# A change to a kernel

A Trainium2 kernel in raw Bass. Each change is traced through the code before it is run; then its result is given, and at the end why.

## The inputs

From the reference program:

~~~python
D_MODEL = 1024
BATCH = 1
SEQ = 512
DEPTH = 2
GRID_W = 64
CTX_LEN = 256
N_EVEN = (DEPTH + 1) // 2
N_ODD = DEPTH // 2
FOURIER_GROUPS = 4
FOURIER_DIM = 128
FOURIER_WIDTH = FOURIER_GROUPS * FOURIER_DIM
NA_HEADS = 8
NA_HEAD_DIM = 64
NA_WIDTH = NA_HEADS * NA_HEAD_DIM
NA_KH_MAX = 8
NA_KW = 16
AB_IN = FOURIER_WIDTH + 3 * NA_WIDTH
AB_OUT = FOURIER_WIDTH + NA_WIDTH
DIFF_HEADS = 8
DIFF_HEAD_DIM = 64
DIFF_V_DIM = 2 * DIFF_HEAD_DIM
DIFF_QK_WIDTH = DIFF_HEADS * 2 * DIFF_HEAD_DIM
DIFF_V_WIDTH = DIFF_HEADS * DIFF_V_DIM
ROPE_THETA = 10000.0
Q_BLOCK = 128
MLP_HIDDEN = 4 * D_MODEL
NORM_EPS = 1e-6
SUBLN_EPS = 1e-5
NEG_INF = -1e30
kernel_name = 'hybrid_fourier_natten_diffattn_dit'
_drawn_inputs = setup_inputs
def setup_inputs(seed: int = 0) -> dict:
    key = jax.random.key(seed)
    ks = jax.random.split(key, 22)
    D = D_MODEL
    def nrm(k, shape, scale):
        return jax.random.normal(k, shape, jnp.float32) * scale
    return {
        'x': nrm(ks[0], (BATCH, SEQ, D), 1.0),
        'c': nrm(ks[1], (BATCH, D), 1.0),
        'ctx': nrm(ks[2], (BATCH, CTX_LEN, D), 1.0),
        'c_ctx': nrm(ks[3], (D,), 1.0),
        'w_mod': nrm(ks[4], (DEPTH, D, 6 * D), 0.5 * D ** -0.5),
        'b_mod': nrm(ks[5], (DEPTH, 6 * D), 0.02),
        'norm_mix_g': 1.0 + nrm(ks[6], (DEPTH, D), 0.02),
        'norm_mlp_g': 1.0 + nrm(ks[7], (DEPTH, D), 0.02),
        'w_mlp_in': nrm(ks[8], (DEPTH, D, MLP_HIDDEN), D ** -0.5),
        'w_mlp_out': nrm(ks[9], (DEPTH, MLP_HIDDEN, D), MLP_HIDDEN ** -0.5),
        'w_in_ab': nrm(ks[10], (N_EVEN, D, AB_IN), D ** -0.5),
        'w_out_ab': nrm(ks[11], (N_EVEN, AB_OUT, D), AB_OUT ** -0.5),
        'na_rpb': nrm(ks[12], (N_EVEN, NA_HEADS, 2 * NA_KH_MAX - 1, 2 * NA_KW - 1), 0.1),
        'w_qkv_diff': nrm(ks[13], (N_ODD, D, 2 * DIFF_QK_WIDTH + DIFF_V_WIDTH), D ** -0.5),
        'w_out_diff': nrm(ks[14], (N_ODD, DIFF_V_WIDTH, D), DIFF_V_WIDTH ** -0.5),
        'diff_lq1': nrm(ks[15], (N_ODD, DIFF_HEAD_DIM), 0.1),
        'diff_lk1': nrm(ks[16], (N_ODD, DIFF_HEAD_DIM), 0.1),
        'diff_lq2': nrm(ks[17], (N_ODD, DIFF_HEAD_DIM), 0.1),
        'diff_lk2': nrm(ks[18], (N_ODD, DIFF_HEAD_DIM), 0.1),
        'diff_subln_g': 1.0 + nrm(ks[19], (N_ODD, DIFF_V_DIM), 0.02),
        'final_norm_g': 1.0 + nrm(ks[20], (D,), 0.02),
    }
def setup_inputs(seed=0):
    import zlib
    import numpy as np
    out = dict(_drawn_inputs(seed))
    spreads = {}
    factors = {'norm_mix_g': 8.0,
     'norm_mlp_g': 4.524,
     'na_rpb': 8.0,
     'diff_lq1': 6.785,
     'diff_lk1': 8.0,
     'diff_lq2': 7.208,
     'diff_lk2': 200.0,
     'diff_subln_g': 200.0,
     'final_norm_g': 25.963}
    for name, (base, spread) in spreads.items():
        noise = np.random.default_rng([zlib.crc32(name.encode()), seed]).standard_normal(out[name].shape)
        drawn = base * np.exp(spread * noise) if base else spread * noise
        out[name] = jnp.asarray(drawn.astype(out[name].dtype))
    for name, factor in factors.items():
        out[name] = (out[name] * factor).astype(out[name].dtype)
    return out
~~~

## The kernel

This version passes the check below. Parts that the changes do not touch are left out, as marked.

~~~python
from contextlib import ExitStack, contextmanager
import numpy as np
import concourse.bass as bass
from concourse import mybir
F32 = mybir.dt.float32
F32R = mybir.dt.float32r
ALU = mybir.AluOpType
ACT = mybir.ActivationFunctionType
AX = mybir.AxisListType
P = 128
D = 1024
KT = D // P
LAT, CTX = 512, 256
TOK = LAT + CTX
NT = TOK // P
ROWS, COLS = 8, 64
HEADS, HD = 8, 64
HID_BLOCKS = 4
# ... lines 19 to 25 stand in the diff
    FIRST[_name] = UNITS
    UNITS += _n
SLOTS = 4
AHEAD = 3
WINDOW = [0, 64, 192, 256]
VARIANT = [0, 1, 1, 2]
# ... lines 32 to 40 left out
NTILES = HPAIRS * NT
class Steps:
    def __init__(self, eng, sem):
        self.eng, self.sem, self.n = eng, sem, 0
# ... lines 45 to 49 left out
    def loop(self, count, per):
        base = self.n
        with self.eng.Fori(0, count) as i:
            self.n = base + i * per
            yield i
        self.n = base + count * per
def build(nc, t):
    ctx = ExitStack()
    with ctx:
        base = 16512
        def at(name, shape, dt, offset):
            return nc.alloc_sbuf_tensor_at(name, shape, dt, offset=offset)
        size = lambda *shape: int(np.prod(shape)) * 4
# ... lines 63 to 76 left out
        w_hi = at("w_hi", [P, SLOTS, 1024], F32R, whi_at)
        w_lo = at("w_lo", [P, SLOTS, 1024], F32R, wlo_at)
# ... lines 79 to 120 left out
        diag = at("diag", [P, NT, P], F32, scr + size(5, TOK))
        assert scr + size(6, TOK) <= mod_at
        q0 = at("q0", [P, 4, TOK], F32, x_at)
        k0 = at("k0", [P, 4, TOK], F32, x_at + size(4, TOK))
        f_hi = at("f_hi", [P, 4, TOK], F32R, rest)
        f_lo = at("f_lo", [P, 4, TOK], F32R, rest + size(4, TOK))
        y_hi, y_lo = f_hi, f_lo
# ... lines 128 to 133 stand in the diff
        v0s = at("v0s", [P, 3, 512], F32, u_at + size(NT, 512))
        pr_at = u_at + size(NT + 3, 512)
        prob0 = at("prob0", [P, 4, 512], F32, pr_at)
        pt0 = at("pt0", [P, 4, 512], F32, pr_at + size(4, 512))
        bias_at = pr_at + size(8, 512) + size(256)
        bias = at("bias", [P, 2, 2, 3, 256], F32, bias_at)
# ... lines 140 to 163 left out
        v1 = at("v1", [P, NT, D], F32, rest + size(HEADS, LAT + TOK))
# ... lines 165 to 194 left out
        ps = ctx.enter_context(nc.psum_tensor("ps", [P, 8, 512], F32))
        ones = ones_r[:].bitcast(F32)
        def sem(name):
            return ctx.enter_context(nc.semaphore(name))
# ... lines 199 to 205 left out
        lo_made = sem("lo_made")
        unit_done = sem("unit_done")
# ... lines 208 to 242 left out
        dsteps = sem("dsteps")
        f_hi_s = sem("f_hi_s")
        f_out = sem("f_out")
        qk_out = sem("qk_out")
        dft_hi_s = sem("dft_hi_s")
# ... lines 248 to 253 stand in the diff
        v0_out = sem("v0_out")
        bias_ok = sem("bias_ok")
        qh_made = sem("qh_made")
        kh_made = sem("kh_made")
        ql_made = sem("ql_made")
        kl_made = sem("kl_made")
# ... lines 260 to 306 left out
        raw_in = [sem(f"raw_in{i}") for i in range(SLOTS)]
# ... lines 308 to 327 left out
        def keys(t_):
            return [slice(LAT, TOK)] if t_ >= 4 else [slice(WINDOW[t_], WINDOW[t_] + 256), slice(LAT, TOK)]
        def span(g):
            return 512 if g % NT < 4 else 256
# ... lines 332 to 339 left out
        def xa(layer, b, i):
            return 40 * layer + 8 + 8 * b + i
        def ha(layer, b, i):
            return 32 * layer + 8 * b + i
        both = ((0, 0, LAT), (1, LAT, CTX))
# ... lines 345 to 350 stand in the diff
        PAIRS = LAT // 256
        def parts(n):
            return [(xl, 0, slice(0, LAT))] + ([(xc, 1, slice(LAT, TOK))] if n == TOK else [])
        ADDED = {1: 0, 2: 32, 3: 40, 4: 72}
        SPLIT = [6, 4, 4, 4, 4]
        WHOLE = [sum(SPLIT[:i]) for i in range(5)]
        HALF = [sum(KT - s for s in SPLIT[:i]) for i in range(5)]
        def part(i, j):
            if i < 3:
                return (xl, 0, slice(0, LAT), slice(0, LAT)) if j == 0 else (xc, 1, slice(0, CTX), slice(LAT, TOK))
            half = slice(256 * j, 256 * j + 256)
            return xl, 0, half, half
# ... lines 363 to 366 left out
        def f_pair(i):
            return 3 if i == 3 else pair_of(FIRST["f"] + i, i, True)
        block = ctx.enter_context(nc.Block())
        @block.sync
        def _(sp):
            def load_half_mod(m):
                i = mod_slot(m)[0]
                for j in range(2):
                    sl = slice(4 * j, 4 * j + 4)
                    sp.dma_start(mod_w[i][:, sl], t["w_mod"][chunk_of(m)][:, sl]).then_inc(big_in[i][j], 16)
# ... lines 377 to 382 left out
            def load_unit(u, s, first=False):
                if not first:
                    sp.wait_ge(lo_made, u - (SLOTS - 1))
                src = t["units"][bass.ds(u, 1)].rearrange("o p n -> p (o n)")
                sp.dma_start(raw[:, s], src).then_inc(raw_in[s], 16)
            def load_mod(b, j, k):
                sp.wait_ge(mod_used, 24 * b + 8 * j + k + 1)
                src = t["w_mod"][bass.ds(mod_chunk(b, j), 1), :, k, :].rearrange("o p n -> p (o n)")
                sp.dma_start(mod_ring[:, k % RING], src).then_inc(mod_in[k % RING], 16)
# ... lines 392 to 407 left out
            def load_early(m, j):
                sp.wait_ge(early_used, 2 * (m - 5) + j + 1)
                sl = slice(4 * j, 4 * j + 4)
                sp.dma_start(mod_w[2][:, sl], t["w_mod"][m][:, sl]).then_inc(big_in[2][j], 16)
            for u in range(FIRST["out0"]):
                load_unit(u + SLOTS, u % SLOTS)
                if u == FIRST["v0"]:
                    sp.wait_ge(unit_done, FIRST["v0"])
# ... lines 416 to 424 left out
            for j in range(3):
                sp.wait_ge(v0_out, j + 2)
                sp.dma_start(v0s[0:64, j], v0[64:128, j]).then_inc(shift_in[j], 16)
                sp.dma_start(v0s[64:128, j], v0[0:64, j + 1]).then_inc(shift_in[j], 16)
# ... lines 429 to 453 left out
            sp.dma_start(cosb[:], t["cos"]).then_inc(table_in, 16)
            sp.dma_start(sinb[:], t["sin"]).then_inc(table_in, 16)
# ... lines 456 to 477 left out
        def _(pool):
            def low(u, s, pieces=1):
                pool.wait_ge(hi_made, u + 1)
                for p in range(pieces):
                    sl = slice(p * (1024 // pieces), (p + 1) * (1024 // pieces))
                    ins = nc.gpsimd.tensor_tensor(w_lo[:, s, sl], raw[:, s, sl], w_hi[:, s, sl].bitcast(F32),
                                                  op=ALU.subtract)
                ins.then_inc(lo_made, 1)
# ... lines 486 to 488 left out
            def norm(i, nxt):
                if i:
                    low(nxt + AHEAD, (nxt + AHEAD) % SLOTS, 4)
                tok = part(i, 1)[3]
                for k in range(KT):
# ... lines 494 to 498 left out
                    nc.gpsimd.tensor_tensor(h_lo[:, k, tok], tmp_b[:, k % 2, tok], h_hi[:, k, tok].bitcast(F32),
                                            op=ALU.subtract).then_inc(h_made, 1)
# ... lines 501 to 533 left out
            def out_low(j):
                hp, sl = j // 3, slice(256 * (j % 3), 256 * (j % 3) + 256)
# ... lines 536 to 585 left out
            def out_square(m):
                pool.wait_ge(o1, m + 1)
                sl = slice(256 * (m % 2), 256 * (m % 2) + 256)
# ... lines 589 to 617 left out
        def _(act):
            def high(u, s, n):
                act.wait_ge(raw_in[s], n)
                if not isinstance(u, int) or u >= SLOTS:
                    act.wait_ge(unit_done, u - (SLOTS - 1))
                nc.scalar.activation(w_hi[:, s], raw[:, s], ACT.Copy).then_inc(hi_made, 1)
            def high_u(u):
                high(u, u % SLOTS, 16 * (u // SLOTS + 1))
# ... lines 626 to 637 left out
            def squares_part(i, m, j):
                x, _, cols, tok = part(i, j)
# ... lines 640 to 647 left out
                nc.scalar.activation(tmp_b[:, m % 2, tok], x[:, m, cols], ACT.Square).then_inc(sqp_made[j], 1)
            def norm_root(i, j):
                c = slice(part(i, j)[3].start // P, part(i, j)[3].stop // P)
                act.wait_ge(norm_sum, 2 * i + j + 1)
                nc.scalar.activation(stat[:, 40 + c.start:40 + c.stop], ps[:, 6 + j, 0:width(c)],
                                     ACT.Sqrt, bias=eps_c[:, 0:1], scale=1.0 / D).then_inc(norm_sqrt, 1)
            def h_high(i, j, k):
                _, v, _, tok = part(i, j)
                shift = gate(i // 2, 3 * (i % 2), v, k)
                act.wait_ge(t_made, step(i, j, k) + 1)
                if i == 1 and j == 0 and k == 4:
                    act.wait_ge(unit_done, FIRST["mlp0"])
# ... lines 660 to 663 left out
                nc.scalar.activation(h_hi[:, k, tok], tmp_a[:, k % 2, tok], ACT.Identity, bias=shift).then_inc(hh_made, 1)
# ... lines 665 to 687 left out
            def last_tail():
# ... lines 689 to 698 left out
                nc.scalar.activation(rows_last[:], ps[:, 7, 0:256], ACT.Copy).then_inc(rows_copied, 1)
            def mlp(layer):
                u0 = FIRST[f"mlp{layer}"]
                def blk(b, first, last):
                    for i in range(12 if last else 16):
# ... lines 704 to 706 left out
                        if i < 8:
                            act.wait_ge(unit_done, u + 16 * b + 1)
# ... lines 709 to 730 left out
            def half_rows(m):
                bank = mod_banks(m)[0]
# ... lines 733 to 735 left out
                nc.scalar.activation(mod_acc[:, m % 2], ps[:, bank], ACT.Copy).then_inc(half_out, 1)
# ... lines 737 to 749 left out
            high_u(0)
            half_rows(1)
            high_u(1)
            high_u(2)
# ... lines 754 to 761 left out
            high_u(3)
            for j in range(2):
                for k in range(4, KT):
                    h_high(0, j, k)
            for i in range(4):
                u = FIRST["f"] + i
# ... lines 768 to 775 stand in the diff
            act.wait_ge(table_in, 16)
            nc.scalar.activation(dft_hi[:], dft_raw[:], ACT.Copy).then_inc(dft_hi_s, 1)
            for name, dst, scale in (("q0", q0, -1.0 / 8), ("k0", k0, 1.0)):
                for i in range(4):
                    u = FIRST[name] + i
                    high_u(u + AHEAD)
                    act.wait_ge(unit_done, u + 1)
                    for bank, c0, n in even:
                        ins = nc.scalar.activation(dst[:, i, c0:c0 + n], ps[:, 2 * (u % 2) + bank, 0:n],
                                                   ACT.Copy, scale=scale)
                    ins.then_inc(qk_out, 1)
                    if u in (5, 7, 9):
# ... lines 788 to 806 stand in the diff
                if hp == 1:
                    act.wait_ge(unit_done, FIRST["out0"])
                nc.scalar.activation(q_hi[hp][:], q0[:, hp], ACT.Copy).then_inc(qh_made, 1)
            def keys_high(hp):
                nc.scalar.activation(k_hi[hp][:], k0[:, hp], ACT.Copy).then_inc(kh_made, 1)
            def bias_high(hp, v):
# ... lines 813 to 815 left out
                for i in range(2):
                    nc.scalar.activation(bias_hi[i][v][:], bias[:, hp % 2, i, v], ACT.Copy).then_inc(bh_made, 1)
# ... lines 818 to 824 left out
            def spread_rows(j):
# ... lines 826 to 828 left out
                nc.scalar.activation(o0_raw[j % 2][:], ps[:, 6 + j % 2, 256:512], ACT.Copy).then_inc(rows_out, 1)
            def out_high(j):
                act.wait_ge(od_made, j + 1)
                nc.scalar.activation(o0_hi[:, j // 3, 256 * (j % 3):256 * (j % 3) + 256], o0_raw[j % 2][:],
                                     ACT.Copy).then_inc(oh_made, 1)
            act.wait_ge(mod_done, PE_MODS)
            nc.scalar.activation(ident_r[:], ident[:], ACT.Copy).then_inc(ident_ok, 1)
# ... lines 836 to 842 left out
            act.wait_ge(unit_done, FIRST["out0"])
            for n in range(NT):
                nc.scalar.activation(v0[:, n], ps[:, V0_BANK[n]], ACT.Copy).then_inc(v0_out, 1)
# ... lines 846 to 871 left out
            for i in range(16):
# ... lines 873 to 875 left out
                if i < 8:
                    act.wait_ge(unit_done, u + 1)
                    nc.scalar.activation(k1[:, i, LAT:TOK], ps[:, 2 * (i % 3) + 1, 0:CTX], ACT.Copy).then_inc(kc_out, 1)
            def keys_high1(h):
                nc.scalar.activation(akh[h % 2][:], k1[:, h], ACT.Copy).then_inc(kh1, 1)
            for j in range(2):
                for i in range(4 - j):
                    high_u(FIRST["v1"] + 4 * j + i + AHEAD)
                if j == 0:
                    act.wait_ge(rope_done, 1)
                    act.wait_ge(unit_done, FIRST["v1"] + 4)
                    for n in range(NT):
                        nc.scalar.activation(v1[:, n, 0:512], ps[:, V1_BANK[0][n]], ACT.Copy).then_inc(v1_out, 1)
            nc.scalar.activation(stat[:, 62:63], eps_c[:, 0:1], ACT.Exp)
            act.wait_ge(unit_done, FIRST["v1"] + 6)
# ... lines 891 to 893 left out
            for n in range(0, NT, 2):
                act.wait_ge(v1_full, n + 1)
                nc.scalar.activation(v1[:, n, 512:D], ps[:, V1_BANK[1][n]], ACT.Copy).then_inc(v1_out, 1)
            def turned1(n, j):
# ... lines 898 to 901 left out
                nc.scalar.activation(aturn[m % 2][:, 3 * j:3 * j + 3, P * (n % 2):P * (n % 2) + P],
                                     turn_ps.rearrange("p (c q) -> p c q", c=3), ACT.Copy).then_inc(th1, 1)
            def out_copy(m):
                act.wait_ge(pv1, m + 1)
                nc.scalar.activation(o_raw[:, m // 2, 256 * (m % 2):256 * (m % 2) + 256], out_ps,
                                     ACT.Copy).then_inc(o1, 1)
# ... lines 908 to 919 left out
            def head_high(h):
                act.wait_ge(sub_t, h + 1)
                nc.scalar.activation(o1_hi[:, h], sub_x[:, h % 2], ACT.Copy, scale=subg[:, 1:2]).then_inc(sub_hi, 1)
# ... lines 923 to 955 left out
        def _(dve):
            st = Steps(dve, dsteps)
            V = nc.vector
            tt = V.tensor_tensor
# ... lines 960 to 995 left out
            def extract(b, j, vs, m=None):
                if m is None:
                    bank, buf = 4, mod_acc
                    dve.wait_ge(mod_rows, 4 + 3 * b + j + 1)
                    m = mod_chunk(b, j)
                else:
                    bank, buf = 6, early_acc[m % 2]
# ... lines 1003 to 1031 left out
            def sum_part(i, m, j):
                tok = part(i, j)[3]
# ... lines 1034 to 1038 left out
            def norm_root(i, j):
                c0, c1 = part(i, j)[3].start // P, part(i, j)[3].stop // P
# ... lines 1041 to 1045 left out
            def add_part(i, m, j):
                x, v, cols, _ = part(i, j)
# ... lines 1048 to 1057 left out
            def t_part(i, j, k):
                x, v, cols, tok = part(i, j)
# ... lines 1060 to 1065 left out
            def h_low(i, k):
                _, v, _, tok = part(i, 0)
# ... lines 1068 to 1124 left out
            def result(j, k):
                cols = part(4, j)[2]
                V.scalar_tensor_tensor(out=out_t[:, k, cols], in0=xl[:, k, cols], scalar=gains[:, 4, k:k + 1],
                                       in1=ps[:, 6 + j, 0:width(cols)], op0=ALU.mult, op1=ALU.mult).then_inc(out_made, 1)
            def last_tail():
                tail(4)
                sum_part(4, 5, 1)
                dve.wait_ge(lo_made, UNITS)
# ... lines 1133 to 1145 left out
            def add_x(layer, units, par, i, m, count):
                dve.wait_ge(unit_done, units)
# ... lines 1148 to 1157 left out
            def hidden(layer, b, i):
# ... lines 1159 to 1167 left out
                tt(hid_lo[:, i, 0:n], tmp_b[:, i % 2, 0:n], hid_hi[:, i, 0:n].bitcast(F32),
                   op=ALU.subtract).then_inc(hid_made, 1)
# ... lines 1170 to 1203 left out
            st.wait(V.tensor_scalar(ctmp[:], ctmp[:], 1.0, None, ALU.add))
            st.wait(V.reciprocal(ctmp[:], ctmp[:]))
            st.wait(tt(cact[:], cond[:], ctmp[:], op=ALU.mult))
            V.tensor_copy(cact_wide[:, :, 0:2], cact[:]).then_inc(cact_ok, 1)
            def half_add(m):
                dve.wait_ge(half_turned, half_index(m) + 1)
                c = chunk_of(m)
                tt(mods[:, c], ps[:, mod_banks(m)[1], 0:8].rearrange("p (c v) -> p v c", v=2),
                   b_mod[:, c].unsqueeze(1).broadcast_to([P, 2, 4]), op=ALU.add).then_inc(mod_done, 1)
            dve.wait_ge(x_in, 32)
            tt(ssum[:, 0:LAT], xl[:, 0], xl[:, 0], op=ALU.mult).then_inc(sq_made, 1)
            tt(ssum[:, LAT:TOK], xc[:, 0], xc[:, 0], op=ALU.mult).then_inc(sq_summed, 1)
# ... lines 1216 to 1219 left out
            tt(lam_t[0:HD, 0:2], lam[:, :, 0], lam[:, :, 1], op=ALU.mult).then_inc(lam_ok, 1)
            V.tensor_reduce(group_sum[:], ident[:].rearrange("p (g v) -> p v g", g=4)[:, 0:2], AX.X, ALU.add).then_inc(group_ok, 1)
# ... lines 1222 to 1229 left out
            st.wait(V.scalar_tensor_tensor(out=lam_t[:, 4:5], in0=lam_t[:, 3:4], scalar=LAM_INIT,
                                           in1=lam_t[:, 2:3], op0=ALU.subtract, op1=ALU.subtract))
# ... lines 1232 to 1234 left out
            scales(0, (0,))
            first_norm(0)
            half_add(2)
            half_add(3)
            scales(0, (1,))
            first_norm(1)
# ... lines 1241 to 1249 stand in the diff
                f_low(i)
            early_steps(4, range(4, KT))
            f_low(3)
            early_split(4)
            early_steps(5, range(2))
            dve.wait_ge(dft_hi_s, 1)
            tt(dft_lo[:], dft_raw[:], dft_hi[:].bitcast(F32), op=ALU.subtract).then_inc(dft_lo_s, 1)
            dve.wait_ge(dft_lo_s, 1)
            early_steps(5, (2, 3))
            for m in (5, 6, 7):
                half_add(m + 3)
                extract(0, 0, 2, m - 1)
                early_steps(m, range(4, KT))
                early_split(m)
                if m < 7:
# ... lines 1265 to 1284 stand in the diff
                V.tensor_reduce(stat[:, c:c + 1], ps[:, c, 0:span(g)], AX.X, ALU.min).then_inc(m_made, 1)
            def inverse(g):
                dve.wait_ge(e_made, 2 * g + 2)
                if g >= 4:
                    dve.wait_ge(pv_made, g - 3)
# ... lines 1290 to 1296 left out
            def out_scaled(j):
                dve.wait_ge(rows_out, j + 1)
                tt(o0_raw[j % 2][:], ps[:, 6 + j % 2, 0:256], o0_raw[j % 2][:], op=ALU.mult).then_inc(od_made, 1)
# ... lines 1300 to 1310 left out
            for i in range(4):
                u = FIRST["out0"] + i
# ... lines 1313 to 1323 left out
            for i in range(16):
                u = FIRST["k1"] + i
                src = ps[:, 2 * (i % 3), 0:LAT]
                dst = k1[:, i, 0:LAT] if i < 8 else q1[:, i - 8]
                f = 1.0 if i < 8 else -1.0 / 8
                dve.wait_ge(unit_done, u + 1)
                st.wait(V.stream_shuffle(rt[:, 0], src, swap))
# ... lines 1331 to 1334 left out
                st.wait(tt(dst, rt[:, 1], rt[:, 2], op=ALU.add))
            dve.sem_inc(rope_done, 1)
            for n in range(1, NT, 2):
                if n < NT - 1:
                    dve.wait_ge(v1_full, n + 1)
                else:
                    dve.wait_ge(unit_done, FIRST["out1"])
                V.tensor_copy(v1[:, n, 512:D], ps[:, V1_BANK[1][n]]).then_inc(v1_dve, 1)
# ... lines 1343 to 1353 left out
            def combine(n):
                d = 29 + 2 * (n % 3)
                V.scalar_tensor_tensor(out=aprob[:, n % 3, 0], in0=aprob[:, n % 3, 1], scalar=stat[:, d:d + 1],
                                       in1=aprob[:, n % 3, 0], op0=ALU.mult, op1=ALU.add).then_inc(a1, 1)
# ... lines 1358 to 1375 left out
            def head_scales(g):
# ... lines 1377 to 1379 left out
                tt(sub_rl[:, g], sub_r[:, 1, g], sub_rh[:, g].bitcast(F32), op=ALU.subtract).then_inc(sub_rec, 1)
            head_scales(0)
            for h in range(HEADS + 1):
                if h == 5:
                    head_scales(1)
                if h < HEADS:
# ... lines 1386 to 1388 left out
                    tt(sub_x[:, h % 2], o_raw[:, h], ps[:, 4 + h % 2], op=ALU.mult).then_inc(sub_t, 1)
                if h >= 1:
                    dve.wait_ge(sub_hi, h)
                    V.scalar_tensor_tensor(out=o1_lo[:, h - 1], in0=sub_x[:, (h - 1) % 2], scalar=subg[:, 1:2],
                                           in1=o1_hi[:, h - 1].bitcast(F32), op0=ALU.mult,
                                           op1=ALU.subtract).then_inc(sub_lo, 1)
# ... lines 1395 to 1404 left out
        def _(pe):
            mm = nc.tensor.matmul
            def three(out, a, b, start, stop, last=None):
                mm(out, a[0], b[1], start=start, stop=False)
                mm(out, a[1], b[0], start=False, stop=False)
                return mm(out, a[0], b[0], start=False, stop=stop)
            def unit(u, s, par, hi, lo, chunks, k_wait=None):
                pe.wait_ge(lo_made, u + 1)
# ... lines 1413 to 1419 left out
                ins.then_inc(unit_done, 1)
            def unit_pair(u, s, par, hi, lo, chunks, second_free, k_wait):
                order = [(0, 0), (0, 1), (1, 0), (1, 1)] + [(j, k) for k in range(2, 6) for j in range(2)]
                for j, k in order + [(0, 6), (0, 7), (1, 6), (1, 7)]:
                    if k == 0:
                        if j:
                            second_free()
                        pe.wait_ge(lo_made, u + j + 1)
# ... lines 1428 to 1444 left out
            def norm_sums(i, j):
                tok = part(i, j)[3]
# ... lines 1447 to 1451 left out
            def norm_spread(i, j):
                tok = part(i, j)[3]
# ... lines 1454 to 1456 left out
            def tail(i, u, hi, lo, after_first=None):
                def half(m, j):
                    s, tok = (u + m) % SLOTS, part(i, j)[3]
# ... lines 1460 to 1483 left out
            def first_three(i, u, pairs):
                order = [(0, 0), (0, 1), (1, 0), (1, 1), (0, 2), (1, 2), (0, 3), (1, 3)]
# ... lines 1486 to 1488 left out
                for p in range(2):
                    tok = part(i, p)[3]
                    bank, col = (p, 0) if i < 3 else (0, tok.start)
# ... lines 1492 to 1509 left out
            def head_three(p, steps):
                tok = part(0, p)[3]
                for j, k in steps:
                    u = FIRST["f"] + j
                    if p == 0 and k == 0:
                        pe.wait_ge(lo_made, u + 1)
# ... lines 1516 to 1519 left out
                    if p and k == KT - 1:
                        ins.then_inc(unit_done, 1)
            def values(u, j, start, stop, banks_free=None, order=range(NT), banks=V_BANK, full=None):
                s = u % SLOTS
                pe.wait_ge(lo_made, u + 1)
                for n in order:
                    if banks_free:
                        banks_free(n)
                    for kk in range(2):
                        k = 2 * j + kk
                        ins = three(ps[:, banks[n]], (h_hi[:, k, P * n:P * n + P], h_lo[:, k, P * n:P * n + P]),
                                    (w_hi[:, s, 512 * kk:512 * kk + 512], w_lo[:, s, 512 * kk:512 * kk + 512]),
                                    start and kk == 0, stop and kk == 1)
                    if full and n < NT - 1:
                        ins.then_inc(full, 1)
                ins.then_inc(unit_done, 1)
# ... lines 1536 to 1642 left out
            for i in range(12):
# ... lines 1644 to 1646 left out
                elif i >= 6:
                    pe.wait_ge(qk_out, i - 5)
                if i < 3:
                    continue
                unit(u, u % SLOTS, f_pair(i) if i == 3 else u % 2, *h_t, even)
                if i == 4:
                    half_turn(8)
                elif i in (6, 8, 10):
# ... lines 1655 to 1657 left out
                if i in (5, 6, 8, 10):
                    early_mm(2 + i // 2)
                if i == 3:
                    pe.wait_ge(f_out, 3)
                    half_mm(8)
                elif i in (5, 7, 9):
# ... lines 1664 to 1712 stand in the diff
                    pe.wait_ge(ql_made, hp + 1)
                    pe.wait_ge(kl_made, hp + 1)
                if g >= 2:
                    pe.wait_ge(e_made, 2 * (g - 2) + 2)
                elif g == 1:
                    pe.wait_ge(v0_out, 4)
                tok = slice(P * t_, P * t_ + P)
# ... lines 1720 to 1726 left out
                for j, ks in enumerate(keys(t_)):
                    for n, (a, b) in enumerate(((q_lo, k_hi), (q_hi, k_lo), (q_hi, k_hi))):
                        for i in range(2):
                            ins = mm(ps[:, 2 * (g % 2) + i, 256 * j:256 * j + 256], a[hp][64 * i:64 * i + 64, tok],
# ... lines 1731 to 1743 left out
            def weigh(g):
# ... lines 1745 to 1747 left out
                if g == 0:
                    pe.wait_ge(v0_out, NT)
# ... lines 1750 to 1756 left out
                lat = {0: (v0[:, 0], v0[:, 1]), 1: (v0s[:, 0], v0s[:, 1]), 2: (v0s[:, 1], v0s[:, 2]),
                       3: (v0[:, 2], v0[:, 3])}
                vs = (lat[t_] if t_ < 4 else ()) + (v0[:, 4], v0[:, 5])
                c0 = P * (g % 2)
# ... lines 1761 to 1810 left out
            def scores1(n):
# ... lines 1812 to 1817 left out
                elif n == 0:
                    pe.wait_ge(v1_out, NT + 1)
                else:
                    pe.wait_ge(v1_out, NT + 2)
                    pe.wait_ge(v1_dve, 2)
                tok = slice(P * (n % 4), P * (n % 4) + P)
# ... lines 1824 to 1842 left out
            def turn1(n, j):
# ... lines 1844 to 1847 left out
                else:
                    pe.wait_ge(v1_out, NT + 3)
# ... lines 1850 to 1922 left out
            unit_pair(u, u % SLOTS, u % 2, *o_t, both[:1], lambda: None, head_wait)
            for i in range(2, 4):
                u = FIRST["out1"] + i
                pe.wait_ge(x_added, 40 + i - 1)
                unit(u, u % SLOTS, u % 2, *o_t, both[:1])
# ... lines 1928 to 1930 left out
def _order():
    t = np.arange(LAT)
    return (t % ROWS) * COLS + t // ROWS
def _stationary(w):
    n = w.shape[1] // P
    return w.reshape(KT, P, n, P).transpose(2, 1, 0, 3).reshape(n, P, D)
def _moving(w):
    n = w.shape[1] // 512
    return w.reshape(4, 2, P, n, 512).transpose(3, 0, 2, 1, 4).reshape(4 * n, P, D)
def _mlp(w_in, w_out):
    u = []
    for b in range(HID_BLOCKS):
        u += [_stationary(w_in[:, D * b:D * b + D]), _stationary(w_out[D * b:D * b + D])]
    return u
def _dft(n, order, scale):
    a = 2 * np.pi * (np.outer(order, order) % n) / n
# ... lines 1947 to 1955 stand in the diff
    freq = np.float32(10000.0) ** (-np.arange(nf, dtype=np.float32) / np.float32(nf))
    ang = np.zeros((P, LAT), np.float32)
    sign = np.zeros((P, 1), np.float32)
    for p in range(P):
        pos = order // COLS if p % 64 < 32 else order % COLS
        ang[p] = pos.astype(np.float32) * freq[p % nf]
        sign[p] = -1.0 if p % 32 < nf else 1.0
    cos = np.cos(ang.astype(np.float64)).astype(np.float32)
    sin = (np.sin(ang.astype(np.float64)) * sign).astype(np.float32)
    mask = np.zeros((P, 3, 32), np.float32)
    for v, qt in ((0, 0), (1, 1), (2, 3)):
        col = 16 * qt + np.arange(P) // ROWS
        start = np.clip(col - 8, 0, COLS - 16)
        key = WINDOW[qt] // ROWS + np.arange(32)
        ok = (key[None] >= start[:, None]) & (key[None] < start[:, None] + 16)
        mask[:, v] = np.where(ok, 0.0, -NEG)
    oneh = np.zeros((P, HEADS - 1, 32), np.float32)
# ... lines 1973 to 1975 left out
    return units, dict(dft128=dft128, cos=cos, sin=sin, mask=mask, ident=np.eye(P, dtype=np.float32),
                       oneh=oneh)
def _bias(rpb):
    q = np.arange(P)
    k = np.arange(256)
    out = []
    for v, qt in ((0, 0), (1, 1), (2, 3)):
        qc, qr = 16 * qt + q // ROWS, q % ROWS
        kc, kr = WINDOW[qt] // ROWS + k // ROWS, k % ROWS
        dr = kr[None] - qr[:, None] + 7
        dc = np.clip(kc[None] - qc[:, None], -15, 15) + 15
        out.append(rpb[:, dr, dc])
    return np.stack(out, axis=2)
# ... lines 1989 to 1991 left out
def _layout(i):
    order = _order()
    tables, d = _tables()
    w_ab, w_qkv = i["w_in_ab"][0], i["w_qkv_diff"][0]
    units = ([_stationary(w_ab[:, :1536])] + [tables] + [_moving(w_ab[:, 1536:])] + [_stationary(i["w_out_ab"][0])]
# ... lines 1997 to 2025 left out
~~~

## The check

Each version is built for the chip and then run in the instruction-level simulator with its race detector on. The run must end, and the outputs must be finite and agree with the reference within bounds. A version can fail by a data race, a semaphore race, a deadlock, NaN or inf, wrong values, a read of memory that it has not written, or a refusal by the build. The simulator fills memory that was never written with NaN and refuses most reads of bytes that still belong to an earlier tile.

## Change 1, to the kernel above

~~~diff
--- before.py
+++ after.py
@@ -19,7 +19,7 @@
 EPS, SUB_EPS = 1e-6, 1e-5
 LAM_INIT = 0.8 - 0.6 * float(np.exp(-0.3))
 NEG = -1e30
-STAGES = [("f", 4), ("q0", 4), ("k0", 4), ("dft", 5), ("v0", 4), ("out0", 8), ("mlp0", 64),
+STAGES = [("f", 4), ("q0", 4), ("k0", 4), ("dft", 3), ("v0", 4), ("out0", 8), ("mlp0", 64),
           ("k1", 8), ("q1", 8), ("v1", 8), ("out1", 8), ("mlp1", 64)]
 FIRST, UNITS = {}, 0
 for _name, _n in STAGES:
@@ -128,6 +128,7 @@
         u_at = rest + 2 * size(4, TOK)
         u_hi = at("u_hi", [P, NT, 4, 256], F32R, u_at)
         u_lo = at("u_lo", [P, NT, 4, 256], F32R, u_at + size(NT, 4, 256))
+        u_sum = at("u_sum", [P, NT, 4, 256], F32, u_at + size(NT, 4, 256))
         dft_raw = at("dft_raw", [P, 256], F32, mod_at)
         assert u_at + 2 * size(NT, 4, 256) <= mod_at + size(RING, 512)
         v0 = at("v0", [P, NT, 512], F32, u_at)
@@ -248,6 +249,8 @@
         dft_lo_s = sem("dft_lo_s")
         u_mm = sem("u_mm")
         u_hi_s = sem("u_hi_s")
+        u_copy_s = sem("u_copy_s")
+        u_sum_s = sem("u_sum_s")
         u_lo_s = sem("u_lo_s")
         y_hi_s = sem("y_hi_s")
         y_lo_s = sem("y_lo_s")
@@ -345,6 +348,25 @@
         EVEN = TOK // 2
         even = ((0, 0, EVEN), (1, EVEN, EVEN))
         V_BANK = [0, 1, 2, 3, 6, 7]
+        def fold(p):
+            return p // 2, p % 2
+        def f_parts(i):
+            for bank, c0, n in both if i < 3 else even:
+                lat = max(0, min(LAT, c0 + n) - c0)
+                if lat:
+                    yield bank, 0, lat, (lambda buf, c0=c0, n=lat: buf[:, i, 0:LAT].rearrange(
+                        "p (s q r) -> p q s r", s=2, r=4)[:, c0 // ROWS:(c0 + n) // ROWS])
+                if lat < n:
+                    yield bank, lat, n - lat, lambda buf, c0=c0 + lat, n=n - lat: buf[:, i, c0:c0 + n]
+        def f_ps(i, bank, c0, n):
+            src = ps[:, 2 * f_pair(i) + bank, c0:c0 + n]
+            return src.rearrange("p (q s r) -> p q s r", s=2, r=4) if bank == 0 or c0 == 0 and i == 3 else src
+        def u_pair(buf, n, g):
+            return buf[:, n, 2 * g:2 * g + 2].rearrange("p g c -> p (g c)")
+        def y_half(buf, g, e):
+            return buf[:, g, 0:LAT].rearrange("p (c two r) -> p c two r", two=2, r=ROWS)[:, :, e]
+        def y_ps(g, e):
+            return ps[:, 2 * e + g // 2, 256 * (g % 2):256 * (g % 2) + 256].rearrange("p (c r) -> p c r", r=ROWS)
         V0_BANK = [4, 5, 2, 3, 6, 7]
         V1_BANK = [V_BANK, [2, 3, 4, 5, 6, 7]]
         NORM_TOK = [TOK, TOK, TOK, LAT, LAT]
@@ -768,8 +790,8 @@
                 if i:
                     high_u(u + AHEAD)
                 act.wait_ge(unit_done, u + 1)
-                for bank, c0, n in both if i < 3 else even:
-                    ins = nc.scalar.activation(f_hi[:, i, c0:c0 + n], ps[:, 2 * f_pair(i) + bank, 0:n], ACT.Copy)
+                for bank, c0, n, cols in f_parts(i):
+                    ins = nc.scalar.activation(cols(f_hi), f_ps(i, bank, c0, n), ACT.Copy)
                 ins.then_inc(f_hi_s, 1)
                 if i == 3:
                     half_rows(8)
@@ -788,19 +810,31 @@
                         half_rows((u + 13) // 2)
             act.wait_ge(dft_lo_s, 1)
             act.wait_ge(mod_done, PE_MODS)
-            for n in range(2 * NT):
-                act.wait_ge(u_mm, n + 1)
-                nc.scalar.activation(u_hi[:, n // 2, 2 * (n % 2):2 * (n % 2) + 2].rearrange("p g c -> p (g c)"),
-                                     ps[:, V_BANK[n % 6]], ACT.Copy).then_inc(u_hi_s, 1)
-            for i in range(5):
-                high_u(FIRST["dft"] + i + AHEAD)
-            for g in range(4):
-                act.wait_ge(unit_done, FIRST["dft"] + 4)
-                nc.scalar.activation(y_hi[:, g, 0:LAT], ps[:, g], ACT.Copy).then_inc(y_hi_s, 1)
+            for m in range(4):
+                act.wait_ge(u_mm, m + 1)
+                nc.scalar.activation(u_pair(u_hi, 4 + m // 2, m % 2), ps[:, V_BANK[m]], ACT.Copy).then_inc(u_hi_s, 1)
+            for p in range(5):
+                if p < 4:
+                    g, half = fold(p)
+                    act.wait_ge(u_mm, 5 + 2 * p)
+                    nc.scalar.activation(u_pair(u_sum, 2 * half + 1, g), ps[:, V_BANK[(4 + 2 * p) % 6]],
+                                         ACT.Copy).then_inc(u_copy_s, 1)
+                if p:
+                    g, half = fold(p - 1)
+                    for e in range(2):
+                        act.wait_ge(u_sum_s, 2 * p - 1 + e)
+                        nc.scalar.activation(u_pair(u_hi, 2 * half + e, g), u_pair(u_sum, 2 * half + e, g),
+                                             ACT.Copy).then_inc(u_hi_s, 1)
+            high_u(FIRST["dft"] + AHEAD)
             for g in range(2):
-                act.wait_ge(unit_done, FIRST["dft"] + 5)
+                act.wait_ge(unit_done, FIRST["dft"] + 1)
                 nc.scalar.activation(y_hi[:, 2 * g:2 * g + 2, LAT:TOK],
-                                     ps[:, 6 + g].rearrange("p (g c) -> p g c", g=2), ACT.Copy).then_inc(y_hi_s, 1)
+                                     ps[:, 4 + g].rearrange("p (g c) -> p g c", g=2), ACT.Copy).then_inc(y_hi_s, 1)
+            for e in range(2):
+                high_u(FIRST["dft"] + 1 + e + AHEAD)
+                for g in range(4):
+                    act.wait_ge(unit_done, FIRST["dft"] + 2 + e)
+                    nc.scalar.activation(y_half(y_hi, g, e), y_ps(g, e), ACT.Copy).then_inc(y_hi_s, 1)
             for i in range(2):
                 high_u(FIRST["v0"] + i + AHEAD)
             def queries_high(hp):
@@ -1241,9 +1275,8 @@
             def f_low(i):
                 u = FIRST["f"] + i
                 dve.wait_ge(f_hi_s, i + 1)
-                for bank, c0, n in both if i < 3 else even:
-                    ins = tt(f_lo[:, i, c0:c0 + n], ps[:, 2 * f_pair(i) + bank, 0:n],
-                             f_hi[:, i, c0:c0 + n].bitcast(F32), op=ALU.subtract)
+                for bank, c0, n, cols in f_parts(i):
+                    ins = tt(cols(f_lo), f_ps(i, bank, c0, n), cols(f_hi).bitcast(F32), op=ALU.subtract)
                 ins.then_inc(f_out, 1)
             early_steps(4, range(4))
             for i in range(3):
@@ -1265,20 +1298,35 @@
                     early_steps(m + 1, range(4))
             half_add(11)
             extract(0, 0, 2, 7)
-            for n in range(2 * NT):
-                sl = slice(2 * (n % 2), 2 * (n % 2) + 2)
-                dve.wait_ge(u_hi_s, n + 1)
-                tt(u_lo[:, n // 2, sl].rearrange("p g c -> p (g c)"), ps[:, V_BANK[n % 6]],
-                   u_hi[:, n // 2, sl].rearrange("p g c -> p (g c)").bitcast(F32), op=ALU.subtract).then_inc(u_lo_s, 1)
+            for m in range(4):
+                dve.wait_ge(u_hi_s, m + 1)
+                tt(u_pair(u_lo, 4 + m // 2, m % 2), ps[:, V_BANK[m]], u_pair(u_hi, 4 + m // 2, m % 2).bitcast(F32),
+                   op=ALU.subtract).then_inc(u_lo_s, 1)
+            for p in range(5):
+                if p < 4:
+                    g, half = fold(p)
+                    dve.wait_ge(u_copy_s, p + 1)
+                    dve.wait_ge(u_mm, 6 + 2 * p)
+                    for e in range(2):
+                        tt(u_pair(u_sum, 2 * half + e, g), u_pair(u_sum, 2 * half + 1, g), ps[:, V_BANK[(5 + 2 * p) % 6]],
+                           op=ALU.subtract if e else ALU.add).then_inc(u_sum_s, 1)
+                if p:
+                    g, half = fold(p - 1)
+                    for e in range(2):
+                        dve.wait_ge(u_hi_s, 3 + 2 * p + e)
+                        tt(u_pair(u_lo, 2 * half + e, g), u_pair(u_sum, 2 * half + e, g),
+                           u_pair(u_hi, 2 * half + e, g).bitcast(F32), op=ALU.subtract).then_inc(u_lo_s, 1)
             scales(1)
-            for g in range(4):
-                dve.wait_ge(y_hi_s, g + 1)
-                tt(y_lo[:, g, 0:LAT], ps[:, g], y_hi[:, g, 0:LAT].bitcast(F32), op=ALU.subtract).then_inc(y_lo_s, 1)
             for g in range(2):
-                dve.wait_ge(y_hi_s, 5 + g)
+                dve.wait_ge(y_hi_s, 1 + g)
                 sl = slice(2 * g, 2 * g + 2)
-                tt(y_lo[:, sl, LAT:TOK], ps[:, 6 + g].rearrange("p (g c) -> p g c", g=2),
+                tt(y_lo[:, sl, LAT:TOK], ps[:, 4 + g].rearrange("p (g c) -> p g c", g=2),
                    y_hi[:, sl, LAT:TOK].bitcast(F32), op=ALU.subtract).then_inc(y_lo_s, 1)
+            for e in range(2):
+                for g in range(4):
+                    dve.wait_ge(y_hi_s, 3 + 4 * e + (g | 1))
+                    tt(y_half(y_lo, g, e), y_ps(g, e), y_half(y_hi, g, e).bitcast(F32),
+                       op=ALU.subtract).then_inc(y_lo_s, 1)
             def least(g, i):
                 dve.wait_ge(s_made, 2 * g + i + 1)
                 c = 2 * (g % 2) + i
@@ -1664,49 +1712,62 @@
                     half_mm((i + 13) // 2)
             pe.wait_ge(f_out, 4)
             pe.wait_ge(dft_lo_s, 1)
-            for n in range(2 * NT):
-                tok = slice(P * (n // 2), P * (n // 2) + P)
-                if n in (0, 2):
-                    pe.wait_ge(qk_out, 8 if n else 7)
-                if n == 4:
+            def spectrum(m):
+                if m in (0, 2):
+                    pe.wait_ge(qk_out, 8 if m else 7)
+                if m == 4:
                     pe.wait_ge(mod_done, PE_MODS)
-                if n >= 6:
-                    pe.wait_ge(u_lo_s, n - 5)
+                if m >= 10:
+                    pe.wait_ge(u_sum_s, 2)
+                elif m >= 6:
+                    pe.wait_ge(u_lo_s, m - 5)
+                p, side = divmod(m - 4, 2)
+                pair, half = fold(p) if m >= 4 else (m % 2, 0)
+                def tokens(buf, g):
+                    if m < 4:
+                        return buf[:, g, P * (4 + m // 2):P * (5 + m // 2)]
+                    c0 = 256 * side + P * half
+                    return buf[:, g, c0:c0 + P]
                 for j in range(2):
-                    g = 2 * (n % 2) + j
-                    ins = three(ps[:, V_BANK[n % 6], 256 * j:256 * j + 256], (f_hi[:, g, tok], f_lo[:, g, tok]),
+                    g = 2 * pair + j
+                    ins = three(ps[:, V_BANK[m % 6], 256 * j:256 * j + 256], (tokens(f_hi, g), tokens(f_lo, g)),
                                 (dft_hi[:], dft_lo[:]), True, True)
                 ins.then_inc(u_mm, 1)
-            for i in range(4):
-                u = FIRST["dft"] + i
-                s = u % SLOTS
-                pe.wait_ge(lo_made, u + 1)
-                for g in range(4):
-                    c = slice(P * (i // 2), P * (i // 2) + P)
-                    if i == 0:
-                        pe.wait_ge(u_lo_s, 7 + g)
-                    for j in range(2):
-                        n = 2 * (i % 2) + j
-                        ins = three(ps[:, g], (u_hi[:, n, g, c], u_lo[:, n, g, c]),
-                                    (w_hi[:, s, 512 * j:512 * j + 512], w_lo[:, s, 512 * j:512 * j + 512]),
-                                    i == 0 and j == 0, i == 3 and j == 1)
-                ins.then_inc(unit_done, 1)
-            u = FIRST["dft"] + 4
+            for m in range(2 * NT):
+                spectrum(m)
+            u = FIRST["dft"]
             s = u % SLOTS
             pe.wait_ge(lo_made, u + 1)
-            pe.wait_ge(u_lo_s, 2 * NT)
+            pe.wait_ge(u_lo_s, 4)
             for g in range(4):
                 for j in range(4):
                     c = slice(P * (j // 2), P * (j // 2) + P)
                     n = 4 + j % 2
-                    ins = three(ps[:, 6 + g // 2, 256 * (g % 2):256 * (g % 2) + 256], (u_hi[:, n, g, c], u_lo[:, n, g, c]),
+                    ins = three(ps[:, 4 + g // 2, 256 * (g % 2):256 * (g % 2) + 256], (u_hi[:, n, g, c], u_lo[:, n, g, c]),
                                 (w_hi[:, s, 256 * j:256 * j + 256], w_lo[:, s, 256 * j:256 * j + 256]), j == 0, j == 3)
             ins.then_inc(unit_done, 1)
+            for e in range(2):
+                u = FIRST["dft"] + 1 + e
+                s = u % SLOTS
+                pe.wait_ge(lo_made, u + 1)
+                for g in range(4):
+                    if e == 0 and g % 2 == 0:
+                        pe.wait_ge(u_lo_s, 7 + 2 * g)
+                    elif g == 0:
+                        pe.wait_ge(u_lo_s, 2 * NT)
+                    for j in range(4):
+                        c = slice(P * (j // 2), P * (j // 2) + P)
+                        n = 2 * (j % 2) + e
+                        ins = three(ps[:, 2 * e + g // 2, 256 * (g % 2):256 * (g % 2) + 256],
+                                    (u_hi[:, n, g, c], u_lo[:, n, g, c]),
+                                    (w_hi[:, s, 256 * j:256 * j + 256], w_lo[:, s, 256 * j:256 * j + 256]), j == 0, j == 3)
+                ins.then_inc(unit_done, 1)
             def y_free(n):
-                if n >= 2:
-                    pe.wait_ge(y_lo_s, n + 1)
+                if n < 4:
+                    pe.wait_ge(y_lo_s, (1, 2, 8, 10)[n])
             for i in range(4):
-                values(FIRST["v0"] + i, i, i == 0, i == 3, y_free if i == 0 else None, banks=V0_BANK)
+                values(FIRST["v0"] + i, i, i == 0, i == 3, None if i else y_free, range(NT) if i else (0, 1, 4, 5, 2, 3),
+                       V0_BANK)
             def scores(g):
                 hp, t_ = g // NT, g % NT
                 if t_ == 0:
@@ -1947,9 +2008,13 @@
     return np.stack([np.cos(a), -np.sin(a)]) * scale
 def _tables():
     order = _order()
-    cs = _dft(LAT, order, (LAT * P) ** -0.5).reshape(2, 2, 2, P, LAT).transpose(0, 1, 3, 2, 4).reshape(4, P, D)
+    rows = order.reshape(2, 32, ROWS)[:, :, 0:4].reshape(2, P)
+    cols = order.reshape(32, 2, ROWS).transpose(1, 0, 2).reshape(2, 256)
+    turns = 2 * np.pi * (rows[None, :, :, None] * cols[:, None, None, :] % LAT) / LAT
+    cs = np.stack([np.cos(turns), -np.sin(turns)], 1) * (LAT * P) ** -0.5
+    cs = cs.transpose(0, 3, 1, 2, 4).reshape(2, P, D)
     cc = _dft(CTX, np.arange(CTX), (CTX * P) ** -0.5).reshape(4, P, CTX).transpose(1, 0, 2).reshape(1, P, D)
-    units = np.concatenate([cs, cc]).astype(np.float32)
+    units = np.concatenate([cc, cs]).astype(np.float32)
     a = 2 * np.pi * (np.outer(np.arange(P), np.arange(P)) % P) / P
     dft128 = np.concatenate([np.cos(a), np.sin(a)], axis=1).astype(np.float32)
     nf = HD // 4
~~~

### Trace

1. Hunks in order.
- `STAGES`: "dft" goes from 5 to 3 units. FIRST["dft"]=12, v0=15, out0=19.
- New `u_sum`, F32, at the bytes of `u_lo`.
- New semaphores `u_copy_s`, `u_sum_s`.
- Helpers `fold`, `f_parts`, `f_ps`, `u_pair`, `y_half`, `y_ps`.
- ACT `f_hi` copies write permuted columns.
- ACT: 4 context copies, then a `u_sum` copy and `u_hi` copies per p, then y copies from banks 4,5 and 0..3.
- DVE `f_low` uses the same views.
- DVE: context `u_lo`, add and subtract into `u_sum`, `u_lo` in place, new `y_lo` waits.
- PE: `spectrum(m)`, context unit into banks 4,5, two latent units into banks 0..3, new `y_free` and order.
- Host tables: radix-2 split, `cc` first.

2. `f_parts` shapes. For i<3: bank 0 gives the view [:, 0:64] of (q=64,s,r) against 512 PSUM columns rearranged; bank 1 gives lat=0 and a plain 256 piece at 512. For i=3: bank 0 gives q 0:48, 384 columns. Bank 1 has c0=384 and lat=128, so q 48:64 with PSUM offset 0, rearranged because `c0 == 0 and i == 3`; then offset 128, n=256, plain, destination 512:768. Shapes agree and all 768 columns are written.

3. Mathematics. Position t holds token (t%8)*64+t//8. Rows r and r+4 differ by 256 tokens, so s splits the pairs. Column s*256+q*4+r; `c0 = 256*side + P*half` takes q 32*half onward, matching `rows = order.reshape(2,32,8)[:,:,0:4]`. Output parity is that of t//8, the `two` index of `y_half`, matching `cols`. Even outputs use the sum (e=0), odd the difference side0 minus side1 (e=1). Table column block j is (cs=j//2, half=j%2), and PE uses `c` from j//2 and `n = 2*(j%2)+e`. The values are consistent.

4. PSUM bank reuse in `spectrum`. V_BANK=[0,1,2,3,6,7]. m=0..3 use banks 0..3; m=4,5 banks 6,7; m=6..9 banks 0..3; m=10,11 banks 6,7. For m=6..9 `u_lo_s` 1..4 are the DVE reads of banks 0..3, each after `u_hi_s`, which follows ACT's read. For m>=10, `u_sum_s` 2 is the second DVE op of p=0 reading bank 7; it follows `u_copy_s` 1, ACT's read of bank 6. Both banks are free.

5. Bank readers. ACT at p reads V_BANK[(4+2p)%6]: 6, 0, 2, 6 after `u_mm` 5, 7, 9, 11. DVE reads 7, 1, 3, 7 after `u_mm` 6, 8, 10, 12. These are the banks of m=4+2p and 5+2p, and ACT and DVE stay in different banks.

6. The two DVE ops into `u_sum`:
`tt(u_pair(u_sum, 2*half+e, g), u_pair(u_sum, 2*half+1, g), ps[...], op=subtract if e else add)`.
With p=0: e=0 reads `u_sum[1]` and writes `u_sum[0]`; e=1 reads `u_sum[1]` and writes `u_sum[1]`, with no wait between. Question: is e=1's write ordered after e=0's read of the same bytes? This is write after read on one engine, not read after write: both read ACT's data, covered by `u_copy_s`. The Trainium skill, "PSUM — Partial Sum Buffer", states that the VectorE queue is strict FIFO. The Trainium skill, "VectorE: DVE Perf Modes", measures stale data only for a read of what the previous op wrote, and warns that an op that is not held starts earlier. Both ops stream the same 512 elements in the same order at 1x (fp32 with a PSUM input), and the later op starts after the earlier, so each element is read by e=0 before e=1 overwrites it. No semaphore states this order; how the detector treats a same-engine write after read, the Trainium skill does not say. This is the weakest access.

7. `u_lo` in place over `u_sum`. `u_hi_s` counts: 1..4 context, then p=1 gives 5,6, up to p=4 giving 11,12. DVE waits `3+2p+e`: 5,6 at p=1, 11,12 at p=4. Each is the ACT copy that read that same `u_sum` piece, and that copy waited `u_sum_s` 2p-1+e (1,2 up to 7,8), the DVE write of it. So the DVE read of `u_sum` is ordered through ACT, and the overwrite follows ACT's read. Pieces (g, n) differ for every p, so the ACT copy at p+1 touches other bytes. In raw Bass both names are fixed addresses; `u_sum` n=0..3 is written under its name before each read, and `u_lo` before PE reads it.

8. Deadlock test. ACT order: copy p0, copy p1 (`u_mm` 7), hi p0 (`u_sum_s` 1,2), copy p2. DVE order: sums p0, sums p1 (`u_mm` 8), lo p0. PE m=6,7 need `u_lo_s` 1,2, m=10 needs `u_sum_s` 2, all produced earlier. No cycle appears.

9. Context unit. `u_lo_s` 4 covers n=4,5 in both pairs. It writes banks 4,5. The old code first wrote banks 4,5 in `values` with no wait for n<2. PE has passed `mod_done` at PE_MODS at m=4, and DVE's `extract(0, 0, 2, 7)` precedes in program order and takes banks 6 and 7. Other users of banks 4,5 lie in lines left out.

10. Latent units. `u_lo_s`: p0 gives 5,6, p1 7,8, p2 9,10, p3 11,12, with fold = (pair p//2, half p%2). For e=0, g=0: wait 7 covers pair 0, n=0 (5) and n=2 (7). g=2: wait 11 covers pair 1, n=0 (9), n=2 (11). e=1 waits 12. Bank 0 was last read by ACT at p=1 and bank 1 by DVE at p=1; count 7 follows `u_hi_s` 7, which follows `u_sum_s` 3 and `u_copy_s` 2; bank 1 is written only after count 11, which follows later waits on `u_sum_s` 4. Banks 2,3 follow count 12. Groups in one bank run one after another, so `start` clears only finished groups.

11. y copies. `y_hi` aliases `f_hi`; `unit_done` 13 follows all spectrum matmuls on PE, which complete in order. `y_hi_s`: 1,2 context, 3..6 e=0, 7..10 e=1. DVE waits `3+4e+(g|1)`: 4,4,6,6,8,8,10,10, so both ACT reads of a bank finish first. ACT reads banks 0,1 while PE writes 2,3. No bank is shared.

12. `y_free`. V0_BANK=[4,5,2,3,6,7], order 0,1,4,5,2,3. n=0,1 wait `y_lo_s` 1,2 (banks 4,5); n=2,3 wait 8,10 (banks 2,3). Banks 6,7 were last read at p=3, behind `u_lo_s` 12. The last matmul raises `unit_done`. The total of `y_lo_s` rises from 6 to 10, and wait 10 in `y_free` already places PE behind every y write.

13. Weight ring. ACT issues `high_u` 15, 16, 17, then v0's 18, 19, continuous from k0's last, 14. `high(15)` needs `unit_done` 12; `high(16)` needs 13; `high(17)` needs 14. PE unit 13 needs `lo_made` 14, independent of these. Slots use u%4, and out0=19 shifts them by two. Loops with hardware counters that depend on slot parity, including the pool's `low` loop and the sync loops, are in lines left out; mlp0 moves from 29 to 27.

14. Forecast. Counts, banks, shapes and tables agree on the printed lines. The riskiest new access is the e=1 overwrite of `u_sum` right after the e=0 read on DVE, with no wait between; the in-place `u_lo` write is closed by `dve.wait_ge(u_hi_s, 3 + 2 * p + e)`. A race report on that pair is the possible fault, followed by a build objection to the F32 and F32R names sharing bytes. A pass is expected.

Verdict before the run: it passes the check (chance of passing: 57 in 100).

### Result

The version passed the check. It also gave the right result on a Trainium2 chip.

## Why change 1 passed

A near version failed with a data race:

~~~text
PsumBankConflict: PSUM bank conflict (core 0): DVE READ(ps) and the earlier Activation READ(ps) both use PSUM bank 0, partitions 0-31, and nothing orders them: the earlier instruction is Activation instruction #114 and engine DVE is only synchronized with Activation instructions through #113.
Prior Instruction I-1906 : ACT Activation wait:S[unit_done]>=14 out=[dt.float32r@f_hi_94_set+768:[[3072, 128], [16, 32], [1, 8]]] in=[dt.float32@ps_set+256:[[4096, 128], [1, 256]], 0, 1, 0] func=ActivationFunctionType.Copy  update:S[y_hi_s]++1
[cut]
~~~

From that version to this one:

~~~diff
--- before.py
+++ after.py
@@ -1325,5 +1325,5 @@
             for e in range(2):
                 for g in range(4):
-                    dve.wait_ge(y_hi_s, 3 + 4 * e + g)
+                    dve.wait_ge(y_hi_s, 3 + 4 * e + (g | 1))
                     tt(y_half(y_lo, g, e), y_ps(g, e), y_half(y_hi, g, e).bitcast(F32),
                        op=ALU.subtract).then_inc(y_lo_s, 1)
~~~

The tightest place is the latent y evacuation. `y_ps(g, e)` is bank `2 * e + g // 2`, so g=0,1 share one bank and g=2,3 another. ACT copies them one by one, raising `y_hi_s` to 3..6 for e=0 and 7..10 for e=1. The Trainium skill, "PSUM — Partial Sum Buffer", states that two engines on one bank and quadrant collide, read against read and at disjoint columns included. The wait `3 + 4 * e + (g | 1)` gives 4,4,6,6,8,8,10,10, so DVE enters a bank only after both ACT reads of it.

The near version waited `3 + 4 * e + g`: 3 at e=0, g=0. DVE then read bank 0, columns 0:256, while ACT's next copy was unordered. The message names that copy: I-1906, `wait:S[unit_done]>=14`, input `ps_set+256`, output `f_hi_94_set+768`, which is `y_hi` (alias of `f_hi`) at g=1, e=0. DVE was synchronized through #113, one short of #114. Message and skill page agree. The near version on the chip is not run; by that page such an overlap raises `PSUM_COLLISION` and corrupts the reads.

The `u_sum` overwrite on DVE has no wait between add and subtract; the detector raised nothing on this pair and the chip run was right.

The trace in hindsight. The forecast was right. Step 11 decided it: "DVE waits `3+4e+(g|1)`: 4,4,6,6,8,8,10,10", both ACT reads of a bank first. Step 14 ranked the DVE write after read on `u_sum` as riskiest, while the near version broke at the wait of step 11. The result settles the doubts of step 14: the detector raised nothing on that pair, and the build took the F32 and F32R names on shared bytes. Steps 9 and 13 rested on left-out lines (other users of banks 4,5, slot parity); the pass shows they held.

To carry over. When a change packs two outputs into one PSUM bank that ACT and DVE both read, check that DVE's wait covers ACT's last read of that bank, not only the read of the same columns.
